# A change to a kernel

A Trainium2 kernel in Tile. Each change is traced through the code before it is run; then its result is given, and at the end why.

## The inputs

From the reference program:

~~~python
D_MODEL = 2048
BATCH = 1
SEQ = 256
DEPTH = 2
GRID_W = 64
CTX_LEN = 256
HEAD_DIM = 128
H_A = 4
WIN_H = 8
WIN_W = 16
H_B = 8
KV_B = 2
H_C = 4
DC = HEAD_DIM // 2
Q_BLOCK = 128
ROPE_THETA = 10000.0
EPS = 1e-6
A_W = H_A * HEAD_DIM
B_QW = H_B * HEAD_DIM
B_KW = KV_B * HEAD_DIM
C_W = H_C * HEAD_DIM
GATE_W = 3 * D_MODEL
SPLITS = (A_W, A_W, A_W, A_W, B_QW, B_KW, B_KW, B_QW, C_W, C_W, C_W, C_W, GATE_W)
N_IN = sum(SPLITS)
kernel_name = "hybrid_natten_gqa_diffattn_prefix_dit"
_drawn_inputs = setup_inputs
def setup_inputs(seed: int = 0) -> dict:
    key = jax.random.key(seed)
    ks = jax.random.split(key, 24)
    f32 = jnp.float32
    sd = D_MODEL ** -0.5
    def nrm(k, shape, s):
        return jax.random.normal(k, shape, f32) * s
    return {
        "x": nrm(ks[0], (BATCH, SEQ, D_MODEL), 1.0),
        "c": nrm(ks[1], (BATCH, D_MODEL), 1.0),
        "ctx": nrm(ks[2], (BATCH, CTX_LEN, D_MODEL), 1.0),
        "c_ctx": nrm(ks[3], (D_MODEL,), 1.0),
        "norm_w": 1.0 + nrm(ks[4], (DEPTH, D_MODEL), 0.02),
        "w_ada": nrm(ks[5], (DEPTH, D_MODEL, 3 * D_MODEL), 0.5 * sd),
        "b_ada": nrm(ks[6], (DEPTH, 3 * D_MODEL), 0.01),
        "w_in": nrm(ks[7], (DEPTH, D_MODEL, N_IN), sd),
        "b_gate": nrm(ks[8], (DEPTH, GATE_W), 0.01),
        "rpb": nrm(ks[9], (DEPTH, H_A, 2 * WIN_H - 1, 2 * WIN_W - 1), 0.02),
        "q_norm_w": 1.0 + nrm(ks[10], (DEPTH, HEAD_DIM), 0.02),
        "k_norm_w": 1.0 + nrm(ks[11], (DEPTH, HEAD_DIM), 0.02),
        "lam_q1": nrm(ks[12], (DEPTH, DC), 0.1),
        "lam_k1": nrm(ks[13], (DEPTH, DC), 0.1),
        "lam_q2": nrm(ks[14], (DEPTH, DC), 0.1),
        "lam_k2": nrm(ks[15], (DEPTH, DC), 0.1),
        "subln_w": 1.0 + nrm(ks[16], (DEPTH, HEAD_DIM), 0.02),
        "w_bo_a": nrm(ks[17], (DEPTH, A_W, D_MODEL), A_W ** -0.5),
        "w_bo_b": nrm(ks[18], (DEPTH, B_QW, D_MODEL), B_QW ** -0.5),
        "w_bo_c": nrm(ks[19], (DEPTH, C_W, D_MODEL), C_W ** -0.5),
        "w_out": nrm(ks[20], (DEPTH, D_MODEL, D_MODEL), sd),
        "final_norm_w": 1.0 + nrm(ks[21], (D_MODEL,), 0.02),
    }
def setup_inputs(seed=0):
    import zlib
    import numpy as np
    out = dict(_drawn_inputs(seed))
    spreads = {}
    factors = {'norm_w': 8.0,
     'b_ada': 8.0,
     'b_gate': 8.0,
     'rpb': 8.0,
     'q_norm_w': 8.0,
     'k_norm_w': 8.0,
     'lam_q1': 7.184,
     'lam_k1': 5.605,
     'lam_q2': 6.353,
     'lam_k2': 8.0,
     'subln_w': 8.0,
     'final_norm_w': 2.763}
    for name, (base, spread) in spreads.items():
        noise = np.random.default_rng([zlib.crc32(name.encode()), seed]).standard_normal(out[name].shape)
        drawn = base * np.exp(spread * noise) if base else spread * noise
        out[name] = __import__('jax').numpy.asarray(drawn.astype(out[name].dtype))
    for name, factor in factors.items():
        out[name] = (out[name] * factor).astype(out[name].dtype)
    return out
~~~

## The kernel

This version passes the check below. Parts that the changes do not touch are left out, as marked.

~~~python
import math
import numpy as np
import concourse.bacc as bacc
import concourse.bass as bass
import concourse.tile as tile
from concourse import mybir
from concourse.bass_utils import run_bass_kernel_spmd
from concourse.masks import make_identity
F32 = mybir.dt.float32
F32R = mybir.dt.float32r
AF = mybir.ActivationFunctionType
ALU = mybir.AluOpType
AX = mybir.AxisListType
P = 128
D = 2048
KT = D // P
T = 512
LAT = 256
DEPTH = 2
EPS = 1e-6
NEG = -1e30
GRID = 64
WIN_W = 16
AQ, AK, AV, AZ = 0, 512, 1024, 1536
BQ, BK, BV, BZ = 2048, 3072, 3328, 3584
CQ, CK, CV, CZ = 4608, 5120, 5632, 6144
GA, GB, GC = 6656, 8704, 10752
# ... lines 28 to 51 left out
JOBS = job_columns()
JOB_INDEX = {key: n for n, key in enumerate(JOBS)}
PARAM_COLS = {}
for _name, _width in (("norm_w", 16), ("b_ada", 48), ("b_gate", 48), ("q_norm", 1), ("k_norm", 1), ("subln", 1), ("final", 16)):
    PARAM_COLS[_name] = (sum(w for _, w in PARAM_COLS.values()), _width)
N_PARAM = sum(w for _, w in PARAM_COLS.values())
def rope_tables():
    pos = np.arange(LAT)
    row = (pos // GRID).astype(np.float32)
    col = (pos % GRID).astype(np.float32)
    def table(n):
        inv = np.float32(10000.0) ** (-np.arange(n, dtype=np.float32) / np.float32(n))
        ang = np.concatenate([row[:, None] * inv, col[:, None] * inv], axis=-1).astype(np.float32)
        return np.cos(ang).T.astype(np.float32), np.sin(ang).T.astype(np.float32)
# ... lines 66 to 73 left out
def window_mask():
    c = np.arange(GRID)
    start = np.clip(c - WIN_W // 2, 0, GRID - WIN_W)
    inside = (c[None] >= start[:, None]) & (c[None] < start[:, None] + WIN_W)
    m = np.where(inside, 0.0, NEG).astype(np.float32)
    return np.concatenate([m, m])
def pair_sum_selector():
    sel = np.zeros((P, 2), np.float32)
    for j in range(4):
        sel[32 * j, 0] = 1.0
        sel[32 * j + 1, 1] = 1.0
    return sel
class Stream:
    def __init__(self, free):
        self.clock = 0.0
        self.threads = []
        self.free = dict(free)
    def spawn(self, gen, delay=0.0):
        self.threads.append([self.clock + delay, None, gen])
    def ready(self, th):
        return th[1] is None or th[1]()
    def resume(self, th):
        try:
            got = next(th[2])
        except StopIteration:
            self.threads.remove(th)
            return
        delay, cond = got if isinstance(got, tuple) else (got, None)
        th[0], th[1] = self.clock + delay, cond
    def tick(self):
        for th in list(self.threads):
            if th[0] <= self.clock and self.ready(th):
                self.resume(th)
    def force(self, cond):
        while not cond():
            ready = [th for th in self.threads if self.ready(th)]
            assert ready, ("no thread can go on", self.free, [(t[2].__qualname__, t[2].gi_frame.f_lineno) for t in self.threads])
            th = min(ready, key=lambda t: t[0])
            self.clock = max(self.clock, th[0])
            self.resume(th)
    def need(self, **n):
        fits = lambda: all(self.free[k] >= v for k, v in n.items())
        while not fits():
            yield 0.0, fits
        self.take(**n)
    def take(self, **n):
        for k, v in n.items():
            self.free[k] -= v
            assert self.free[k] >= 0, k
    def give(self, **n):
        for k, v in n.items():
            self.free[k] += v
    def main_need(self, **n):
        self.force(lambda: all(self.free[k] >= v for k, v in n.items()))
        self.take(**n)
BUFS = {"v": 6, "qk": 6, "pt": 3, "p": 4, "n": 3, "e": 3, "f": 1}
BANKS = {"acc": 4, "s": 2, "t": 1, "o": 1}
AHEAD = 2
class Trunk:
    def __init__(self, tc, ins, out):
        self.tc, self.nc, self.i, self.out = tc, tc.nc, ins, out
        self.st = Stream({**BUFS, **BANKS, "x": 17, "norm": 1, "heads": 2})
    def open_pools(self, stack):
        tc = self.tc
        self.hp = stack.enter_context(tc.tile_pool(name="h", bufs=16))
        self.xp = stack.enter_context(tc.tile_pool(name="x", bufs=17))
        self.wp = stack.enter_context(tc.tile_pool(name="w", bufs=3))
        self.ap = stack.enter_context(tc.tile_pool(name="a", bufs=6))
        self.cp = stack.enter_context(tc.tile_pool(name="c", bufs=1))
        self.ps = stack.enter_context(tc.tile_pool(name="ps", bufs=1, space=bass.MemoryType.PSUM))
        self.dr = stack.enter_context(tc.tile_pool(name="dr", bufs=1, space=bass.MemoryType.DRAM))
        stack.enter_context(tc.manual_schedule())
    def buf(self, tag, name, shape=(P, T), dtype=F32):
        t = self.ap.tile(list(shape), dtype, tag=tag, bufs=BUFS[tag], name=name)
        return t
    def xt(self, name, dtype=F32):
        t = self.xp.tile([P, T], dtype, tag="x", name=name)
        return t
    def ht(self, name):
        t = self.hp.tile([P, 2, T], F32R, tag="h", name=name)
        return t
    def bank(self, name, tag="acc"):
        t = self.ps.tile([P, T], F32, tag=tag, bufs=BANKS[tag], name=name)
        return t
    def columns(self):
        t = self.ap.tile([P, 2], F32, tag="mz", bufs=6, name="mz")
        return t
    def split(self, hi, lo, src):
        self.nc.scalar.copy(hi, src)
        self.nc.vector.tensor_tensor(out=lo, in0=src, in1=hi.bitcast(F32), op=ALU.subtract)
    def mm(self, out, lhsT, rhs, start, stop):
        self.nc.tensor.matmul(out, lhsT=lhsT, rhs=rhs, start=start, stop=stop)
        n = rhs.shape[-1]
        if rhs.dtype == F32R:
            self.st.clock += max(213, 0.422 * n)
            if n == 256:
                self.st.clock -= 104
        else:
            self.st.clock += max(218, 1.68 * n)
    def mm_pairs(self, bank, steps, start, stop):
        for lh, _, r in steps:
            self.nc.tensor.matmul(bank.rearrange("p (a n) -> p a n", a=2), lhsT=lh, rhs=r, start=start, stop=False)
            self.st.clock += 216
            start = False
        yield
        for n, (_, ll, r) in enumerate(steps):
            self.mm(bank[:, LAT * n : LAT * n + LAT], ll, r[:, 0, :], False, stop and n == 1)
        yield
    def fold(self, bank, c0):
        t = self.buf("f", "fold", (P, LAT))
        o = LAT - c0
        self.nc.scalar.copy(t, bank[:, o : o + LAT])
        yield 700.0
        cs = slice(c0, c0 + LAT)
        self.nc.vector.tensor_tensor(out=bank[:, cs], in0=bank[:, cs], in1=t, op=ALU.add)
    def folded(self, bank, c0, then):
        yield from self.st.need(f=1)
        yield from self.fold(bank, c0)
        self.st.give(f=1)
        yield from then
    def mm3(self, out, lh, ll, rh, rl, start, stop):
        self.mm(out, lh, rh, start, False)
        self.mm(out, lh, rl, False, False)
        self.mm(out, ll, rh, False, stop)
    def load_block(self, c):
        c.raw = self.wp.tile(list(c.shape), F32, tag="raw", bufs=3, name="raw")
        self.nc.sync.dma_start(out=c.raw, in_=c.src)
        if c.pre is not None:
            c.pre()
    def split_high(self, c):
        c.w = self.wp.tile([P, 2] + list(c.shape[1:]), F32R, tag="wh", bufs=AHEAD + 1, name="wh")
        c.wh, c.wl = c.w[:, 0], c.w[:, 1]
        self.nc.scalar.copy(c.wh, c.raw)
    def split_low(self, c):
        self.nc.vector.tensor_tensor(out=c.wl, in0=c.raw, in1=c.wh.bitcast(F32), op=ALU.subtract)
    def stream(self, blocks):
        st = self.st
        n = len(blocks)
        done = {"load": 0, "high": 0, "low": 0}
        def upto(what, count):
            while done[what] < min(count, n):
                c = blocks[done[what]]
                done[what] += 1
                if what == "load":
                    self.load_block(c)
                elif what == "high":
                    upto("load", done[what])
                    self.split_high(c)
                else:
                    upto("high", done[what])
                    self.split_low(c)
        def cut(count, ahead=2):
            upto("low", count)
            upto("load", count + ahead)
        self.cut, self.cut_load = cut, lambda count: upto("load", count)
        self.start()
        for at, c in enumerate(blocks):
            c.n = at
            upto("low", at + 1)
            for step, _ in enumerate(c.body(c.w if c.both else c.wh, c.wl)):
                if not c.wave:
                    if step == 1:
                        upto("high", at + AHEAD + 1)
                    elif step == 4:
                        upto("low", at + AHEAD + 1)
                        upto("load", at + AHEAD + 4)
                st.tick()
        st.force(lambda: not st.threads)
    def constants(self):
        nc = self.nc
        c = self.cp
        self.ident = c.tile([P, P], F32, name="ident")
        make_identity(nc, self.ident)
        self.ones = c.tile([P, P], F32R, name="ones")
# ... lines 248 to 250 left out
        self.eps = c.tile([P, 1], F32, name="eps")
        nc.gpsimd.memset(self.eps, EPS)
        self.rope = c.tile([P, 4, LAT], F32, name="rope")
        self.mask = c.tile([P, GRID], F32, name="mask")
        self.sel = c.tile([P, 2], F32, name="sel")
        self.par = [c.tile([P, N_PARAM], F32, name=f"par{l}") for l in range(DEPTH)]
        self.one_b = c.tile([P, KT], F32, name="one_b")
        self.g = [c.tile([P, KT, 2], F32, name=f"g{l}") for l in range(DEPTH)]
        self.s = [c.tile([P, KT, 2], F32, name=f"s{l}") for l in range(DEPTH)]
        self.gate = [c.tile([P, KT, 2], F32, name=f"gate{l}") for l in range(DEPTH)]
        self.lam = [c.tile([P, 1], F32, name=f"lam{l}") for l in range(DEPTH)]
        self.part = c.tile([P, 64, 2, 2], F32, name="part")
    def par_col(self, l, name, n=0):
        at, _ = PARAM_COLS[name]
        return self.par[l][:, at + n : at + n + 1]
    def par_cols(self, l, name, a, b):
        at, _ = PARAM_COLS[name]
        return self.par[l][:, at + a : at + b]
    def scale_cols(self, l, name, f):
        cols = self.par_cols(l, name, 0, PARAM_COLS[name][1])
        self.nc.vector.tensor_scalar(out=cols, in0=cols, scalar1=f, scalar2=None, op0=ALU.mult)
    @staticmethod
    def lam_init(l):
        return 0.8 - 0.6 * math.exp(-0.3 * l)
    def late_constants(self):
# ... lines 276 to 281 left out
            yield 4000.0
            lv = self.buf("p", f"lv{l}", (P, 4, 64))
            lvs.append(lv)
            for j, n in enumerate(("lam_q1", "lam_k1", "lam_q2", "lam_k2")):
                nc.sync.dma_start(out=lv[:, j, :], in_=self.i[n][l : l + 1, :].to_broadcast([P, 64]))
        for l, lv in enumerate(lvs):
            yield 8000.0
            self.scale_cols(l, "b_gate", 0.5)
            self.scale_cols(l, "q_norm", P**-0.5)
            self.scale_cols(l, "subln", 0.5 * (1.0 - self.lam_init(l)))
            dots = self.cp.tile([P, 2], F32, name=f"ldot{l}")
            junk = self.buf("n", f"lj{l}", (P, 64))
            for j in range(2):
                nc.vector.scalar_tensor_tensor(out=junk, in0=lv[:, 2 * j, :], scalar=1.0, in1=lv[:, 2 * j + 1, :], op0=ALU.mult, op1=ALU.mult, accum_out=dots[:, j : j + 1])
            yield 3000.0
            ex = self.cp.tile([P, 2], F32, name=f"lexp{l}")
            nc.scalar.activation(ex, dots, AF.Exp)
            yield 3000.0
            nc.vector.tensor_tensor(out=self.lam[l], in0=ex[:, 0:1], in1=ex[:, 1:2], op=ALU.subtract)
            nc.vector.tensor_scalar(out=self.lam[l], in0=self.lam[l], scalar1=self.lam_init(l), scalar2=None, op0=ALU.add)
    def silu(self, out, x, th):
        nc = self.nc
        nc.scalar.activation(th, x, AF.Tanh, scale=0.5)
        nc.vector.tensor_scalar(out=th, in0=th, scalar1=0.5, scalar2=0.5, op0=ALU.mult, op1=ALU.add)
        nc.vector.tensor_tensor(out=out, in0=x, in1=th, op=ALU.mult)
    def silu_rows(self, vecs):
        nc = self.nc
        rows = {}
        for v in vecs:
            for half in range(2):
                r = rows[v, half] = self.buf("v", f"row{v}{half}", (P, 1024))
                nc.sync.dma_start(out=r, in_=self.i[("c_ctx", "c")[v]][0:1, 1024 * half : 1024 * half + 1024].to_broadcast([P, 1024]))
                yield 3000.0
        for r in rows.values():
            th = self.buf("qk", "rowt", (P, 1024))
            nc.scalar.activation(th, r, AF.Tanh, scale=0.5)
            yield 3000.0
            nc.vector.tensor_scalar(out=th, in0=th, scalar1=0.5, scalar2=0.5, op0=ALU.mult, op1=ALU.add)
            nc.vector.tensor_tensor(out=r, in0=r, in1=th, op=ALU.mult)
        return rows
    def ada_load(self, l, f, half):
        w = self.buf("qk", "wad", (P, 1024))
        self.nc.sync.dma_start(out=w, in_=self.i["w_ada_t"][l, f, half])
        return w
    def ada_dot(self, part, w, half, rows, vecs):
        for n, v in enumerate(vecs):
            junk = w if n == len(vecs) - 1 else self.buf("v", "junk", (P, 1024))
            self.nc.vector.scalar_tensor_tensor(out=junk, in0=w, scalar=1.0, in1=rows[v, half], op0=ALU.mult, op1=ALU.mult, accum_out=part[:, v, half : half + 1])
    def inv_sqrt_small(self, r, v):
        u = self.ap.tile([P, r.shape[-1]], F32, tag="ru", bufs=1, name="ru")
        for _ in self.inv_sqrt(r, v, u):
            pass
    def inv_sqrt(self, r, v, u):
        nc = self.nc
        I32 = mybir.dt.int32
        nc.vector.tensor_scalar(out=u.bitcast(I32), in0=v.bitcast(I32), scalar1=1, scalar2=None, op0=ALU.logical_shift_right)
        nc.vector.tensor_scalar(out=r.bitcast(I32), in0=u.bitcast(I32), scalar1=-1, scalar2=0x5F3759DF, op0=ALU.mult, op1=ALU.add)
        for _ in range(3):
            nc.vector.scalar_tensor_tensor(out=u, in0=r, scalar=-0.5, in1=r, op0=ALU.mult, op1=ALU.mult)
            nc.vector.tensor_tensor(out=u, in0=u, in1=v, op=ALU.mult)
            nc.vector.scalar_tensor_tensor(out=r, in0=u, scalar=1.5, in1=r, op0=ALU.add, op1=ALU.mult)
            yield
    def token_means(self, parts, tokens, tag):
        ms = self.bank("ms", tag)
        for t in tokens:
            for n, part in enumerate(parts):
                self.mm(ms[:, t : t + 1], part[:, P * t : P * t + P], self.ones[:, 0:1].bitcast(F32), n == 0, n == len(parts) - 1)
        return ms
    def mean_rows(self, sq, tag):
        parts = self.buf("n", "sqs", (P, 2, LAT), F32R)
        yield 600.0
        self.nc.scalar.copy(parts[:, 0], sq)
        yield 800.0
        self.nc.vector.tensor_tensor(out=parts[:, 1], in0=sq, in1=parts[:, 0].bitcast(F32), op=ALU.subtract)
        yield 800.0
        ms = self.bank("ms", tag)
        for n in range(2):
            self.mm(ms[:, :LAT], self.ones, parts[:, n], n == 0, n == 1)
        return ms
    def token_inverse(self, ms, tokens):
        n = slice(tokens[0], tokens[-1] + 1)
        v = self.ap.tile([P, 4], F32, tag="rv", bufs=1, name="rv")
        r = self.ap.tile([P, 4], F32, tag="rs", bufs=4, name="rs")
        for c, m in [(n, ms[:, n])] if not isinstance(ms, list) else [(slice(t, t + 1), ms[t][:, 0:1]) for t in tokens]:
            self.nc.vector.tensor_scalar(out=v[:, c], in0=m, scalar1=self.eps, scalar2=None, op0=ALU.add)
        self.inv_sqrt_small(r[:, n], v[:, n])
        return r
    def spread(self, r, tokens, tag):
        row = self.bank("row", tag)
        for t in tokens:
            self.mm(row[:, P * t : P * t + P], r[:, t : t + 1].to_broadcast([P, P]), self.ident, True, True)
        return row
    def token_rows(self, r, tokens, rstd, tag):
        row = self.spread(r, tokens, tag)
        cs = slice(P * tokens[0], P * tokens[-1] + P)
        self.nc.scalar.copy(rstd[:, cs], row[:, cs])
    def scale_x(self, kt, rstd, c0=0, c1=T):
        x = self.xs[kt][:, c0:c1]
        self.nc.vector.tensor_tensor(out=x, in0=x, in1=rstd[:, c0:c1], op=ALU.mult)
    def modulate(self, l, kt, c0=0, c1=T):
        nc = self.nc
        x = self.xs[kt]
        if c1 == T:
            self.h[kt] = self.ht(f"h{l}_{kt}")
        h = self.h[kt]
        hf = self.buf("e", "hf")
        for grp in range(c0 // LAT, c1 // LAT):
            cs = slice(LAT * grp, LAT * grp + LAT)
            nc.scalar.activation(hf[:, cs], x[:, cs], AF.Identity, bias=self.s[l][:, kt, grp : grp + 1], scale=self.g[l][:, kt, grp : grp + 1])
        nc.scalar.copy(h[:, 0, c0:c1], hf[:, c0:c1])
        self.hf[kt] = hf
    def modulate_low(self, kt, c0=0, c1=T):
        h = self.h[kt]
        self.nc.vector.tensor_tensor(out=h[:, 1, c0:c1], in0=self.hf[kt][:, c0:c1], in1=h[:, 0, c0:c1].bitcast(F32), op=ALU.subtract)
    def start(self):
# ... lines 397 to 417 left out
        sums = self.buf("n", "sums")
        def add(sq, first, last):
            for t in range(4):
                self.mm(ms[t][:, 0:1], sq[:, P * t : P * t + P], self.ones[:, 0:1].bitcast(F32), first, last)
        aside = (2, 5, 8)
        for kt in range(KT):
# ... lines 424 to 443 left out
    def load_mod(self):
        if self.mod_at < 4 * KT:
            kt, q = divmod(self.mod_at, 4)
            w = self.buf("qk" if self.mod_at % 2 else "v", "wss", (P, 4, 2 * P))
            self.nc.sync.dma_start(out=w, in_=self.i["w_mod"][kt, q])
            self.wss.append(w)
            self.mod_at += 1
    def ada_rows(self, kt, q):
        if kt >= KT:
            return
        if q == 0:
            self.rows = self.bank(f"ada{kt}", "t")
        w = self.wss.pop(0)
        for j in range(4):
            self.mm(self.rows[32 * j : 32 * j + 32, : 2 * P], self.sil[:, 4 * q + j, :], w[:, j, :], q == 0, q == 3)
        if q == 3:
            self.rowsb = self.buf("p", "rowsb", (P, 2 * P))
            self.nc.scalar.copy(self.rowsb, self.rows[:, : 2 * P])
    def ada_cols(self, kt):
        nc = self.nc
        col = self.bank(f"adac{kt}", "t")
        for j in range(2):
            self.mm(col[:, 2 * j : 2 * j + 2], self.rowsb[:, P * j : P * j + P], self.sel, True, True)
        nc.vector.tensor_scalar(out=self.g[0][:, kt, :], in0=col[:, 0:2], scalar1=self.one_b[:, kt : kt + 1], scalar2=self.par_col(0, "norm_w", kt), op0=ALU.add, op1=ALU.mult)
        nc.vector.tensor_scalar(out=self.s[0][:, kt, :], in0=col[:, 2:4], scalar1=self.par_col(0, "b_ada", kt), scalar2=None, op0=ALU.add)
    def wave_blocks(self, l):
        src = self.i["w_first"][l]
        st = self.st
        qs = slice(0, T) if l == 0 else slice(LAT, T)
        both = {}
        def rows(kt, j, wh, wl, cs=None):
            h, first, last = self.h[kt], kt == 0, kt == KT - 1
            if cs is None:
                cs = qs if j == 4 else slice(0, T)
            elif cs.start == 0:
                first = False
            c = slice(512 + P * (j - 4), 512 + P * (j - 3))
            self.mm3(self.wave[j][:, cs], wh[:, c], wl[:, c], h[:, 0, cs], h[:, 1, cs], first, last)
        def values(kt, tt, wh, wl):
            h, first, last = self.h[kt], kt == 0, kt == KT - 1
            t = slice(P * tt, P * tt + P)
            self.mm3(self.wave[tt], h[:, 0, t], h[:, 1, t], wh[:, 0:512], wl[:, 0:512], first, last)
        def between(kt, step):
            if l == 0:
# ... lines 488 to 513 left out
        def body(kt):
            def go(wh, wl):
                if kt == 0:
# ... lines 517 to 523 left out
                    else:
                        st.force(lambda: self.scaled[LAT])
                        self.cut(blocks[0].n + 3)
                if l == 1 and kt < 3:
                    both[kt] = wh, wl
                    for j in (4, 5, 6):
                        rows(kt, j, wh, wl, slice(LAT, T))
                        yield
                    for tt in (2, 3):
                        values(kt, tt, wh, wl)
                        yield
                    if kt == 2:
                        st.force(lambda: self.scaled[0])
                        for k in range(3):
                            for j in (5, 6):
                                rows(k, j, *both[k], slice(0, LAT))
                                yield
                            for tt in (0, 1):
# ... lines 542 to 548 left out
                if l == 0 and kt == 10:
                    st.spawn(self.late_constants())
                order = [(rows, 4), (rows, 5), (rows, 6)] + [(values, tt) for tt in range(4)]
                if kt == KT - 1:
                    order = order[3:4] + order[:3] + order[4:]
# ... lines 554 to 560 left out
        blocks = [Block(src[kt], (P, 896), body(kt)) for kt in range(KT)]
# ... lines 562 to 565 left out
        st = self.st
# ... lines 567 to 572 left out
            v["tiles"].append(self.buf("v", "v", (P, 1, 2, T), F32R))
# ... lines 574 to 590 left out
    def wave_value(self, acc, v, j):
        self.evac_split(acc, self.value_pair(v, j), (0, T))
        self.st.give(acc=1)
        v["done"] = len(v["tiles"]) == 4
        yield 0.0
    def value_pair(self, v, tt):
        per = 512 // v["width"]
        return v["tiles"][tt // per][:, tt % per]
    def job_blocks(self, key, l, cols, src, rhs, done):
        c0, c1 = cols
        box = {}
        def body(half):
            def go(wh, wl):
                if half == 0:
# ... lines 605 to 623 left out
    def in_blocks(self, l, key, cols, done):
        return self.job_blocks(key, l, cols, self.i["w_main"][l, JOB_INDEX[key]], lambda k: self.h[k], done)
# ... lines 626 to 649 left out
        blocks = [Block(src[n], (P, kk, width), body(n)) for n in range(nchunk)]
# ... lines 651 to 653 left out
    def evac_split(self, acc, dst, cols, scale=1.0):
        nc = self.nc
        c0, c1 = cols
        hi, lo = dst[:, 0, c0:c1], dst[:, 1, c0:c1]
        nc.scalar.activation(hi, acc[:, c0:c1], AF.Copy, scale=scale)
        nc.vector.scalar_tensor_tensor(out=lo, in0=acc[:, c0:c1], scalar=scale, in1=hi.bitcast(F32), op0=ALU.mult, op1=ALU.subtract)
    def new_values(self, width):
        return {"width": width, "tiles": [], "done": False, "heads": 0}
    def value(self, v, tt, part):
        per = 512 // v["width"]
        return v["tiles"][tt // per][:, tt % per, part, :]
# ... lines 665 to 670 left out
                v["tiles"].append(t)
# ... lines 672 to 679 left out
    def v_free(self, v):
        v["heads"] += 1
        if v["heads"] == (8 if v["width"] == 256 else 4):
            self.st.give(v=len(v["tiles"]))
    def rotate(self, x, t, table, half):
        nc = self.nc
        co, si = self.rope[:, table, :], self.rope[:, table + 1, :]
        for a in range(0, P, half):
            b = a + half if (a // half) % 2 == 0 else a - half
            nc.vector.tensor_tensor(out=t[b : b + half], in0=x[a : a + half], in1=si[a : a + half], op=ALU.mult)
            if a % 64:
                yield 500.0
        nc.vector.tensor_tensor(out=x, in0=x, in1=co, op=ALU.mult)
        nc.vector.tensor_tensor(out=x, in0=x, in1=t, op=ALU.add)
    def a_key(self, l, h, box):
        def done(acc):
            yield from self.st.need(qk=1)
            box["k"] = self.buf("qk", "ak", (P, 2, T), F32R)
            self.evac_split(acc, box["k"], (0, T))
            self.st.give(acc=1)
        return done
    def a_query(self, l, h, box, cols):
        def done(acc):
            yield from self.st.need(qk=1)
            q = self.buf("qk", "aq", (P, 2, T), F32R)
            self.evac_split(acc, q, cols, P**-0.5)
            self.st.give(acc=1)
            yield from self.st.need(e=1)
            self.bias[h] = self.bias_tile(l, h)
            self.start_head(l, "A", h, q, box.get("k", self.first_k), qk=2)
        return done
    def norm_rope(self, l, acc, cols, which, name, then):
        nc, st = self.nc, self.st
        c0, c1 = cols
        yield from st.need(norm=1)
        sq = self.buf("n", "bsq")
        nc.scalar.activation(sq[:, c0:c1], acc[:, c0:c1], AF.Square)
        x = self.buf("n", "bx")
        nc.scalar.mul(x[:, c0:c1], acc[:, c0:c1], self.par_col(l, which))
        st.give(acc=1)
        yield 1500.0
        yield from st.need(o=1)
        tokens = range(c0 // P, c1 // P)
        v = self.token_means([sq], tokens, "o")
        yield 1000.0
        r = self.token_inverse(v, tokens)
        yield 3500.0
        row = self.spread(r, tokens, "o")
        yield 1200.0
        nc.vector.tensor_tensor(out=x[:, c0:c1], in0=x[:, c0:c1], in1=row[:, c0:c1], op=ALU.mult)
        st.give(o=1)
        t = self.buf("n", "brot")
        yield from self.rotate(x[:, LAT:T], t[:, :LAT], 0, 64)
        yield from st.need(qk=1)
        yield 2500.0
        dst = self.buf("qk", name, (P, 2, T), F32R)
        nc.scalar.copy(dst[:, 0, c0:c1], x[:, c0:c1])
        yield 800.0
        nc.vector.tensor_tensor(out=dst[:, 1, c0:c1], in0=x[:, c0:c1], in1=dst[:, 0, c0:c1].bitcast(F32), op=ALU.subtract)
        st.give(norm=1)
        then(dst)
    def b_rope(self, l, acc, cols, then):
        nc, st = self.nc, self.st
        c0, c1 = cols
        yield from st.need(norm=1)
        sq = self.buf("n", "bsq")
        nc.scalar.activation(sq[:, c0:c1], acc[:, c0:c1], AF.Square)
        x = self.buf("n", "bx")
        nc.scalar.mul(x[:, c0:c1], acc[:, c0:c1], self.par_col(l, "q_norm"))
        st.give(acc=1)
        yield 1600.0
        yield from st.need(o=1)
        ms = self.token_means([sq], range(c0 // P, c1 // P), "o")
        yield 1500.0
        n = slice(c0 // P, c1 // P)
        rs = self.ap.tile([P, 4], F32, tag="rs", bufs=4, name="rs")
        v = self.ap.tile([P, 4], F32, tag="rv", bufs=1, name="rv")
# ... lines 757 to 760 left out
        st.give(o=1)
        yield from st.need(qk=1)
        dst = self.buf("qk", "bq", (P, 2, T), F32R)
        nc.scalar.copy(dst[:, 0, c0:c1], x[:, c0:c1])
        self.inv_sqrt_small(rs[:, n], v[:, n])
        nc.vector.tensor_tensor(out=dst[:, 1, c0:c1], in0=x[:, c0:c1], in1=dst[:, 0, c0:c1].bitcast(F32), op=ALU.subtract)
        st.give(norm=1)
        then(dst, rs)
    def c_rope(self, acc, cols, scale, then):
        c0, c1 = cols
        st = self.st
        yield from st.need(norm=1)
        x = self.buf("n", "cx")
        self.nc.scalar.activation(x[:, c0:c1], acc[:, c0:c1], AF.Copy, scale=scale)
        st.give(acc=1)
        yield 1000.0
        t = self.buf("n", "crot")
        yield from self.rotate(x[:, LAT:T], t[:, :LAT], 2, 32)
        yield from then(x)
        st.give(norm=1)
    def c_key(self, box):
        def then(x):
            yield from self.st.need(qk=1)
            k = self.buf("qk", "ck", (P, 2, T), F32R)
            self.nc.scalar.copy(k[:, 0, :], x)
            yield 700.0
            self.nc.vector.tensor_tensor(out=k[:, 1, :], in0=x, in1=k[:, 0, :].bitcast(F32), op=ALU.subtract)
            box["k"] = k
        return lambda acc: self.c_rope(acc, (0, T), 1.0, then)
    def c_query(self, l, h, box, cols):
        c0, c1 = cols
        def then(x):
            yield from self.st.need(qk=1)
            q = self.buf("qk", "cq", (P, 2, T), F32R)
            self.nc.scalar.copy(q[:, 0, c0:c1], x[:, c0:c1])
            yield 700.0
            self.nc.vector.tensor_tensor(out=q[:, 1, c0:c1], in0=x[:, c0:c1], in1=q[:, 0, c0:c1].bitcast(F32), op=ALU.subtract)
            self.start_head(l, "C", h, q, box["k"], qk=2)
        return lambda acc: self.c_rope(acc, cols, 0.125, then)
    def bias_tile(self, l, head):
        nc = self.nc
        rpb = self.i["rpb"]
        b = self.buf("e", f"bias{head}", (P, 2, 4, GRID))
        for t in range(2):
            for rr in range(2):
                at = (l * 4 + head) * GRID * 465 + (7 - (2 * t + rr)) * 31 + 15
                nc.sync.dma_start(out=b[64 * rr : 64 * rr + 64, t], in_=bass.AP(rpb.tensor, rpb.offset + at, [[464, GRID], [31, 4], [1, GRID]]))
        return b
    def mask_bias(self, b):
        for t in range(2):
            self.nc.vector.tensor_tensor(out=b[:, t], in0=b[:, t], in1=self.mask[:, None, :].to_broadcast([P, 4, GRID]), op=ALU.add)
    def start_head(self, l, kind, h, q, k, qk, rs=None):
        n = {"A": h, "B": 4 + h, "C": 12 + h}[kind]
        self.st.spawn(self.attend(l, kind, h, n, q, k, self.vals[kind], qk, rs), 4000.0)
    def attend(self, l, kind, h, n, q, k, v, qk, rs):
        nc, st = self.nc, self.st
        yield from st.need(heads=1, x=1)
        o = self.xt(f"o{l}_{n}")
        self.o[n] = o
# ... lines 820 to 824 left out
        groups = ((LAT, 4), (0, 2)) if l == 0 else ((LAT, 4),)
        box = {"left": len(groups)}
        for n_group, (c0, nkt) in enumerate(groups):
            st.spawn(self.group(l, kind, q, k, v, d0, o, bias, rs, c0, nkt, box), 2500.0 * n_group)
        yield 0.0, lambda: box["left"] == 0
        st.give(heads=1, qk=qk)
        if bias is not None:
            st.give(e=1)
        self.v_free(v)
    def group(self, l, kind, q, k, v, d0, o, bias, rs, c0, nkt, outer):
        nc, st = self.nc, self.st
        yield from st.need(pt=2 if nkt == 4 else 1)
        if nkt == 4:
            pth = self.buf("pt", "pth", (P, nkt, 256), F32R)
# ... lines 839 to 843 left out
        for t in range(2):
            st.spawn(self.unit(l, kind, q, k, c0, nkt, t, bias, rs, pth, ptl, box), 1200.0 * t)
        yield 0.0, lambda: box["left"] == 0
        yield 1800.0, lambda: v["done"]
        yield from st.need(o=1)
        op = self.bank("op", "o")
        for kt in range(nkt):
            vh, vl = self.value(v, kt, 0)[:, d0 : d0 + P], self.value(v, kt, 1)[:, d0 : d0 + P]
            self.mm3(op[:, :256], vh, vl, pth[:, kt, :], ptl[:, kt, :], kt == 0, kt == nkt - 1)
        st.give(pt=2 if nkt == 4 else 1)
# ... lines 854 to 858 left out
        else:
            yield from st.need(norm=1)
            sq = self.buf("n", "osq", (P, LAT))
            nc.scalar.activation(sq, op[:, :256], AF.Square)
# ... lines 863 to 874 left out
    def unit(self, l, kind, q, k, c0, nkt, t, bias, rs, pth, ptl, box):
        nc, st = self.nc, self.st
        nk = nkt * P
        qc = slice(c0 + P * t, c0 + P * t + P)
        maps = [slice(0, 64), slice(64, P)] if kind == "C" else [slice(0, P)]
        n = len(maps)
        yield from st.need(s=n, p=n)
        soft = []
        banks = [self.bank("s", "s") for _ in maps]
        for first, second in ((0, 0), (0, 1), (1, 0)):
            for s, m in zip(banks, maps):
                self.mm(s[:, :nk], q[m, first, qc], k[m, second, :nk], first + second == 0, first == 1)
        if n == 2:
            st.clock -= 3 * 0.422 * nk
# ... lines 889 to 904 left out
        st.give(s=n)
# ... lines 906 to 912 left out
            nc.vector.tensor_scalar(out=p1[:, :nk], in0=p1[:, :nk], scalar1=z1, scalar2=self.lam[l], op0=ALU.mult, op1=ALU.mult)
            nc.vector.scalar_tensor_tensor(out=p[:, :nk], in0=p[:, :nk], scalar=z, in1=p1[:, :nk], op0=ALU.mult, op1=ALU.subtract)
        yield 2600.0 if n == 1 else 3000.0
        yield from st.need(t=1)
        tp = self.bank("tp", "t")
        for kt in range(nkt):
            nc.tensor.transpose(tp[:, P * kt : P * kt + P], p[:, P * kt : P * kt + P], self.ident)
            st.clock += 108
        st.give(p=n)
        tpv = tp[:, :nk].rearrange("p (k q) -> p k q", q=P)
        hi, lo = pth[:, :, P * t : P * t + P], ptl[:, :, P * t : P * t + P]
        nc.scalar.copy(hi, tpv)
        yield 1200.0
        nc.vector.tensor_tensor(out=lo, in0=tpv, in1=hi.bitcast(F32), op=ALU.subtract)
        yield 1200.0
        st.give(t=1)
        box["left"] -= 1
    def gate_blocks(self, l, d, j):
        c0, c1 = (0, T) if l == 0 else (LAT, T)
        nc, st = self.nc, self.st
        def done(acc):
            yield from st.need(e=1)
            th = self.buf("e", "th")
            nc.scalar.activation(th[:, c0:c1], acc[:, c0:c1], AF.Tanh, bias=self.par_col(l, "b_gate", 16 * j + d), scale=0.5)
            yield 1500.0
            nc.sync.dma_start(out=self.spill[l][d, :, j, c0:c1], in_=th[:, c0:c1])
            st.give(acc=1)
            yield 1000.0
            st.give(e=1)
        return self.in_blocks(l, (("ga", "gb", "gc")[j], d), (c0, c1), done)
    def dots(self, todo, window, finish):
        st = self.st
        yield from st.need(v=5, qk=6)
        rows = yield from self.silu_rows(sorted({v for t in todo for v in t[3]}))
        halves = [(n, l, f, vecs, half) for n, l, f, vecs in todo for half in range(2)]
        loaded = []
        for at in range(len(halves)):
            while len(loaded) < min(at + 3, len(halves)):
                n, l, f, vecs, half = halves[len(loaded)]
                loaded.append(self.ada_load(l, f, half))
            n, l, f, vecs, half = halves[at]
            self.ada_dot(self.part[:, n], loaded[at], half, rows, vecs)
            loaded[at] = None
            yield window * len(vecs) / sum(len(h[3]) for h in halves)
        st.give(v=5, qk=6)
        finish()
    def both(self, c):
        return c[:, :, None].to_broadcast([P, KT, 2])
    def dots_first(self):
        nc, p = self.nc, self.part
        nc.vector.tensor_tensor(out=p[:, 0:48, :, 0], in0=p[:, 0:48, :, 0], in1=p[:, 0:48, :, 1], op=ALU.add)
        b0, b1 = self.par_cols(0, "b_ada", 0, 48), self.par_cols(1, "b_ada", 0, 48)
        for l, out, n, b, f in ((0, self.gate[0], 0, b0[:, 32:48], 0.5), (1, self.s[1], 16, b1[:, 0:16], None), (1, self.g[1], 32, b1[:, 16:32], 1.0)):
            nc.vector.tensor_tensor(out=out, in0=p[:, n : n + KT, :, 0], in1=self.both(b), op=ALU.add)
            if f is not None:
                nc.vector.tensor_scalar(out=out, in0=out, scalar1=f, scalar2=None, op0=ALU.mult if l == 0 else ALU.add)
        nc.vector.tensor_tensor(out=self.g[1], in0=self.g[1], in1=self.both(self.par_cols(1, "norm_w", 0, KT)), op=ALU.mult)
    def dots_second(self):
        nc, p, gate = self.nc, self.part, self.gate[1][:, :, 1]
        nc.vector.tensor_tensor(out=p[:, 48:64, 1, 0], in0=p[:, 48:64, 1, 0], in1=p[:, 48:64, 1, 1], op=ALU.add)
        nc.vector.tensor_tensor(out=gate, in0=p[:, 48:64, 1, 0], in1=self.par_cols(1, "b_ada", 32, 48), op=ALU.add)
        nc.vector.tensor_scalar(out=gate, in0=gate, scalar1=0.5, scalar2=None, op0=ALU.mult)
    def z_blocks(self, l, i):
        nc, st = self.nc, self.st
        c0, c1 = (0, T) if l == 0 else (LAT, T)
        def done(acc):
            yield 0.0, lambda: self.o[i] is not None
            yield from st.need(e=1, x=1)
            if l == 0 and i % 2 == 0:
                tag = "pt" if i < 4 else "v"
                yield from st.need(**{tag: 1})
                self.pair[i // 2] = self.buf(tag, f"ogl{l}_{i}", (P, 2, T), F32R)
            th = self.buf("e", "zt")
            th = th[:, c0:c1]
            nc.scalar.activation(th, acc[:, c0:c1], AF.Tanh, scale=0.5)
            yield 900.0
            nc.vector.scalar_tensor_tensor(out=th, in0=th, scalar=1.0, in1=acc[:, c0:c1], op0=ALU.add, op1=ALU.mult)
            st.give(acc=1)
            nc.vector.tensor_tensor(out=th, in0=th, in1=self.o[i][:, c0:c1], op=ALU.mult)
            hi = self.xt(f"ogh{l}_{i}", F32R)
            if l == 0:
                lo = self.pair[i // 2][:, i % 2, :]
                self.og[i] = (hi, lo)
            else:
                both = hi.rearrange("p (a n) -> p a n", a=2)
                hi, lo = both[:, 0], both[:, 1]
            nc.scalar.copy(hi, th)
            yield 1500.0 if i < KT - 1 else 500.0
            nc.vector.tensor_tensor(out=lo, in0=th, in1=hi.bitcast(F32), op=ALU.subtract)
            if l == 1:
                self.og[i] = both
            self.ready.add(i)
            st.give(e=1, x=1)
        return self.in_blocks(l, ("z", i), (c0, c1), done)
    def merge_blocks(self, l, d):
        nc, st = self.nc, self.st
        c0, c1 = (0, T) if l == 0 else (LAT, T)
        src = self.i["w_bo"][l, d]
        box = {}
        def pre():
            box["th"] = []
            for j in range(3):
                if j != 1:
                    w = self.buf("qk", "thl", (P, 2, T))
                    nc.sync.dma_start(out=w[:, : 2 - j // 2, c0:c1], in_=self.spill[l][d, :, j : j + 2 - j // 2, c0:c1])
                    box["th"] += [w[:, 0, c0:c1], w[:, 1, c0:c1]]
        def evac(j, acc):
            th = box["th"]
            nc.vector.scalar_tensor_tensor(out=th[j], in0=th[j], scalar=1.0, in1=acc[:, c0:c1], op0=ALU.add, op1=ALU.mult)
            st.give(acc=1)
            if j:
                nc.vector.tensor_tensor(out=th[0], in0=th[0], in1=th[j], op=ALU.add)
            if j == 2:
                y = self.ht(f"y{l}_{d}")
                nc.scalar.copy(y[:, 0, c0:c1], th[0])
                yield 800.0 if d < KT - 1 else 300.0
                nc.vector.tensor_tensor(out=y[:, 1, c0:c1], in0=th[0], in1=y[:, 0, c0:c1].bitcast(F32), op=ALU.subtract)
                self.y[d] = y
            yield 0.0
        bounds = (range(0, 4), range(4, 12), range(12, 16))
        def body(half):
            def go(wh, wl):
                for k in range(8 * half, 8 * half + 8, 1 if l == 0 else 2):
                    j = 0 if k < 4 else 1 if k < 12 else 2
                    b = bounds[j]
                    if k == b[0]:
                        st.main_need(acc=1)
                        box["acc"] = self.bank(f"bo{l}_{d}_{j}")
                    st.force(lambda: k in self.ready)
                    if l == 0:
                        self.mm3(box["acc"], wh[:, k % 8, :], wl[:, k % 8, :], *self.og[k], k == b[0], k == b[-1])
                        yield
                    else:
                        st.force(lambda: k + 1 in self.ready)
                        yield from self.mm_pairs(box["acc"], [(wh[:, (k + i) % 8, :], wl[:, (k + i) % 8, :], self.og[k + i]) for i in range(2)], k == b[0], k == b[-2])
                    if b[-1] in (k, k + 1 if l else k):
                        e = evac(j, box["acc"])
                        st.spawn(e if l == 0 else self.folded(box["acc"], LAT, e))
                if d == KT - 1 and half == 1:
                    st.give(x=16)
                    if l == 0:
                        st.give(v=6, pt=2)
            return go
        return [Block(src[half], (P, 8, P), body(half), pre if half == 0 else None) for half in range(2)]
    def project_blocks(self, l, d, c0, c1):
        nc, st = self.nc, self.st
        box = {}
        def pre():
            xo = self.buf("p", "xo")
            src = self.i["x_t"][d][:, c0:c1] if l == 0 else self.x1[d]
            nc.sync.dma_start(out=xo[:, c0:c1], in_=src)
            box["xo"] = xo
        def done(acc):
# ... lines 1066 to 1084 left out
            if d == KT - 1:
# ... lines 1086 to 1095 left out
                else:
# ... lines 1097 to 1099 left out
                    for k in range(3):
                        if c0:
                            yield 0.0, lambda: self.last_read >= k
                        self.modulate(1, k, c0, c1)
                        if c0:
# ... lines 1105 to 1113 left out
        def rhs(k):
            st.force(lambda: self.y[k] is not None)
            if l == 0 and d == KT - 1 and c0 == 0:
                self.last_read = k
            return self.y[k]
        blocks = self.job_blocks(("wo", d), l, (c0, c1), self.i["w_out"][l, d], rhs, done)
        blocks[0].pre = pre
        return blocks
    def reset(self, l):
        self.o, self.og, self.y, self.pair, self.ready = [None] * 16, [None] * 16, [None] * 16, [None] * 8, set()
    def layer_blocks(self, l):
        qcols = (0, T) if l == 0 else (LAT, T)
        gates = [(d, j) for d in range(KT) for j in range(3)]
        fill = {"A": 1, "B": 1, "C": 1} if l == 0 else {"A": 3, "B": 3, "C": 3}
        blocks = []
        def filler(kind):
            for _ in range(fill[kind]):
                blocks.extend(self.gate_blocks(l, *gates.pop(0)))
        blocks += self.wave_blocks(l)
        blocks[0].first = lambda: self.reset(l)
        for h in range(1, 4):
            filler("A")
            box = {}
            if h > 1:
                blocks += self.in_blocks(l, ("ak", h), (0, T), self.a_key(l, h, box))
            blocks += self.in_blocks(l, ("aq", h), qcols, self.a_query(l, h, box, qcols))
        filler("A")
        blocks += self.v_blocks(l, self.i["w_bv"][l], 4, 256)
        keys = [{}, {}]
        def b_key(g):
            def then(dst):
                keys[g]["k"] = dst
            return lambda acc: self.norm_rope(l, acc, (0, T), "k_norm", "bk", then)
        def b_query(h):
            def then(dst, rs):
                self.start_head(l, "B", h, dst, keys[h // 4]["k"], 2 if h % 4 == 3 else 1, rs)
            return lambda acc: self.b_rope(l, acc, qcols, then)
        for h in range(8):
            if h % 4 == 0:
                blocks += self.in_blocks(l, ("bk", h // 4), (0, T), b_key(h // 4))
            blocks += self.in_blocks(l, ("bq", h), qcols, b_query(h))
            filler("B")
        blocks += self.v_blocks(l, self.i["w_cv"][l], 8, 512)
        for h in range(4):
            box = {}
            blocks += self.in_blocks(l, ("ck", h), (0, T), self.c_key(box))
            blocks += self.in_blocks(l, ("cq", h), qcols, self.c_query(l, h, box, qcols))
            filler("C")
        n = len(blocks)
        for d, j in gates:
            blocks += self.gate_blocks(l, d, j)
        if l == 0:
            window = 10350.0 * (len(gates) + 2.5)
            todo = [(f, 0, 32 + f, (0, 1)) for f in range(KT)] + [(16 + f, 1, f, (0, 1)) for f in range(32)]
            blocks[n].first = lambda: self.st.spawn(self.dots(todo, window, self.dots_first))
        for i in range(16):
            blocks += self.z_blocks(l, i)
        for d in range(KT):
            blocks += self.merge_blocks(l, d)
        cut = KT - 2 if l == 0 else 0
        pieces = [(d, 0, T) for d in range(cut)] + [(d, LAT, T) for d in range(cut, KT)]
        if l == 0:
            pieces += [(d, 0, LAT) for d in range(cut, KT)]
        for d, c0, c1 in pieces:
            blocks += self.project_blocks(l, d, c0, c1)
            if l == 1 and d == 1:
                blocks[-4:] = [blocks[n] for n in (-4, -2, -3, -1)]
            if l == 0 and d == 0:
                late = [(48 + f, 1, 32 + f, (1,)) for f in range(KT)]
                blocks[-2].first = lambda: self.st.spawn(self.dots(late, 120000.0, self.dots_second))
        return blocks
    def run(self):
        nc = self.nc
        self.constants()
        self.h, self.hf = [None] * KT, [None] * KT
        self.vals, self.bias = {}, {}
        self.scaled = {0: False, LAT: False}
        self.last_read = -1
        self.x1 = self.dr.tile([KT, P, LAT], F32, name="x1")
        self.spill = [self.dr.tile([KT, P, 3, T], F32, name=f"spill{l}") for l in range(DEPTH)]
        self.stream(self.layer_blocks(0) + self.layer_blocks(1))
        at = 0
        for n in (1, 1, 2, 4, 4, 4):
            y = self.buf("v", "y", (P, 4, LAT))
            for j in range(n):
                nc.vector.tensor_tensor(out=y[:, j], in0=self.xs[at + j][:, LAT:T], in1=self.rstd[:, LAT:T], op=ALU.mult)
            nc.sync.dma_start(out=self.out[at : at + n].rearrange("k p t -> p k t"), in_=y[:, :n])
            at += n
class Block:
    def __init__(self, src, shape, go, pre=None):
        self.src, self.shape, self.go, self.pre, self.first, self.wave, self.both = src, shape, go, pre, None, False, False
    def body(self, wh, wl):
        if self.first is not None:
            self.first()
        yield from self.go(wh, wl)
def layouts(a):
    f = {}
    tok = np.concatenate([a["ctx"][0], a["x"][0]], axis=0)
    f["x_t"] = np.ascontiguousarray(tok.T).reshape(KT, P, T)
    f["c"] = np.ascontiguousarray(a["c"])
    f["c_ctx"] = np.ascontiguousarray(a["c_ctx"])[None]
    f["c_cols"] = np.ascontiguousarray(np.stack([a["c_ctx"].reshape(KT, P), a["c"][0].reshape(KT, P)], -1).transpose(1, 0, 2))
    w = a["w_in"]
    first = np.concatenate([w[:, :, AV : AV + 512], w[:, :, AQ : AQ + P], w[:, :, AK : AK + 2 * P]], axis=2)
    f["w_first"] = first.reshape(DEPTH, KT, P, 896)
    main = np.empty((DEPTH, len(JOBS), 2, P, 8, P), np.float32)
    for key, c in JOBS.items():
        main[:, JOB_INDEX[key]] = w[:, :, c : c + P].reshape(DEPTH, 2, 8, P, P).transpose(0, 1, 3, 2, 4)
# ... lines 1222 to 1224 left out
    def tiles(m):
        return np.ascontiguousarray(m.reshape(DEPTH, 2, 8, P, KT, P).transpose(0, 4, 1, 3, 2, 5))
# ... lines 1227 to 1243 left out
def kernel(**inputs):
# ... lines 1245 to 1247 left out
    ins = {n: nc.dram_tensor(n, v.shape, mybir.dt.from_np(v.dtype), kind="ExternalInput").ap() for n, v in arrays.items()}
    out = nc.dram_tensor("out", (KT, P, LAT), F32, kind="ExternalOutput").ap()
# ... lines 1250 to 1257 left out
~~~

## The check

Each version is built for the chip and then run in the instruction-level simulator with its race detector on. The run must end, and the outputs must be finite and agree with the reference within bounds. A version can fail by a data race, a semaphore race, a deadlock, NaN or inf, wrong values, a read of memory that it has not written, or a refusal by the build. The simulator fills memory that was never written with NaN and refuses most reads of bytes that still belong to an earlier tile. Tile gives a tile its slot at its first write; tiles of one tag take their slots in the order in which the code first writes them, while other ready work may be reordered; a deadlock over slots is found when the kernel is built.

## Change 1, to the kernel above

~~~diff
--- before.py
+++ after.py
@@ -309,7 +309,7 @@
         rows = {}
         for v in vecs:
             for half in range(2):
-                r = rows[v, half] = self.buf("v", f"row{v}{half}", (P, 1024))
+                r = rows[v, half] = self.buf("qk", f"row{v}{half}", (P, 1024))
                 nc.sync.dma_start(out=r, in_=self.i[("c_ctx", "c")[v]][0:1, 1024 * half : 1024 * half + 1024].to_broadcast([P, 1024]))
                 yield 3000.0
         for r in rows.values():
@@ -325,7 +325,7 @@
         return w
     def ada_dot(self, part, w, half, rows, vecs):
         for n, v in enumerate(vecs):
-            junk = w if n == len(vecs) - 1 else self.buf("v", "junk", (P, 1024))
+            junk = w if n == len(vecs) - 1 else self.buf("p", "junk", (P, 1024), mybir.dt.bfloat16)
             self.nc.vector.scalar_tensor_tensor(out=junk, in0=w, scalar=1.0, in1=rows[v, half], op0=ALU.mult, op1=ALU.mult, accum_out=part[:, v, half : half + 1])
     def inv_sqrt_small(self, r, v):
         u = self.ap.tile([P, r.shape[-1]], F32, tag="ru", bufs=1, name="ru")
@@ -940,21 +940,24 @@
             yield 1000.0
             st.give(e=1)
         return self.in_blocks(l, (("ga", "gb", "gc")[j], d), (c0, c1), done)
-    def dots(self, todo, window, finish):
+    def dots(self, todo, windows, finish):
         st = self.st
-        yield from st.need(v=5, qk=6)
+        yield from st.need(p=1, qk=6)
         rows = yield from self.silu_rows(sorted({v for t in todo for v in t[3]}))
         halves = [(n, l, f, vecs, half) for n, l, f, vecs in todo for half in range(2)]
         loaded = []
+        total, spent = sum(len(h[3]) for h in halves), 0
         for at in range(len(halves)):
-            while len(loaded) < min(at + 3, len(halves)):
+            while len(loaded) < min(at + 2, len(halves)):
                 n, l, f, vecs, half = halves[len(loaded)]
                 loaded.append(self.ada_load(l, f, half))
             n, l, f, vecs, half = halves[at]
             self.ada_dot(self.part[:, n], loaded[at], half, rows, vecs)
             loaded[at] = None
-            yield window * len(vecs) / sum(len(h[3]) for h in halves)
-        st.give(v=5, qk=6)
+            share, window = windows[0] if spent < windows[0][0] * total else windows[-1]
+            spent += len(vecs)
+            yield window * len(vecs) / (share * total)
+        st.give(p=1, qk=6)
         finish()
     def both(self, c):
         return c[:, :, None].to_broadcast([P, KT, 2])
@@ -1010,6 +1013,7 @@
         src = self.i["w_bo"][l, d]
         box = {}
         def pre():
+            st.force(lambda: st.free["qk"] == BUFS["qk"])
             box["th"] = []
             for j in range(3):
                 if j != 1:
@@ -1163,9 +1167,9 @@
         for d, j in gates:
             blocks += self.gate_blocks(l, d, j)
         if l == 0:
-            window = 10350.0 * (len(gates) + 2.5)
+            windows = ((0.78, 10350.0 * (len(gates) - 5)), (0.22, 10350.0 * 10))
             todo = [(f, 0, 32 + f, (0, 1)) for f in range(KT)] + [(16 + f, 1, f, (0, 1)) for f in range(32)]
-            blocks[n].first = lambda: self.st.spawn(self.dots(todo, window, self.dots_first))
+            blocks[n].first = lambda: self.st.spawn(self.dots(todo, windows, self.dots_first))
         for i in range(16):
             blocks += self.z_blocks(l, i)
         for d in range(KT):
@@ -1180,7 +1184,7 @@
                 blocks[-4:] = [blocks[n] for n in (-4, -2, -3, -1)]
             if l == 0 and d == 0:
                 late = [(48 + f, 1, 32 + f, (1,)) for f in range(KT)]
-                blocks[-2].first = lambda: self.st.spawn(self.dots(late, 120000.0, self.dots_second))
+                blocks[-2].first = lambda: self.st.spawn(self.dots(late, ((1.0, 120000.0),), self.dots_second))
         return blocks
     def run(self):
         nc = self.nc
~~~

### Trace

1. Hunks in order.
 - `silu_rows`: the row tiles move from tag `v` to tag `qk`, shape (P, 1024) F32.
 - `ada_dot`: the spare output moves from `v` to tag `p` and becomes bfloat16.
 - `dots`: takes `p=1, qk=6` instead of `v=5, qk=6`, loads 2 ahead instead of 3, and paces by a list of (share, window).
 - `merge_blocks.pre`: adds a `force` until the `qk` count is whole.
 - `layer_blocks`: two callers pass tuples of windows.

2. Tile sizes. `qk` holds (P, 2, 512) F32, 4096 bytes per partition; a row of 1024 F32 is 4096. `p` has 2048-byte members, such as `xo` (P, 512) F32; 1024 bfloat16 elements are 2048 bytes. No slot grows.

3. Does `silu_rows` fit in six `qk` slots? First call: vecs (0, 1), two halves, so 4 rows. `rowt` 0 takes slot 5 and `rowt` 1 slot 6. `rowt` 2 needs the slot of `rowt` 0, whose last reader, `in0=r, in1=th`, was emitted two trips earlier. `rowt` 3 follows `rowt` 1. The rows stay live while short tiles turn over. The old code had the same pattern in `v`: 4 rows held while a `junk` was drawn for each of 96 halves, so slots need not go round in strict order. The late call has 2 rows and peaks at 4.

4. The loop of `dots`, first call: 48 entries, 96 halves, 4 rows live. at=0 loads halves 0 and 1, making 6 tiles. `ada_dot` 0 is then emitted. at=1 loads half 2, which waits for dot 0, emitted earlier on VectorE. At at=50 half 51 takes the slot of half 49, whose dot was emitted at at=49. At at=95 nothing more is loaded. With the old lead of 3 the total would have been 7; `at + 2` closes that. For its slot each DMA waits on earlier vector work, so no cycle arises within this loop.

5. The spare tile in `p`. For vecs (0, 1) one bfloat16 tile is drawn per half, and one `p` is reserved. Units take `p` through `need`. `xo` takes `p` without counting, but its `pre` comes in project blocks, loaded after every merge `pre`; the new `force` makes the first `dots` finish before those. The late call has vecs (1,), so `junk = w` and no `p` tile is written.

6. Does a bfloat16 `out` spoil the sum? Only context halves (n=0) use it, and nothing reads `junk`. The result used is `accum_out=part[:, v, half : half + 1]`, in F32 `part`. The Trainium skill's VectorE page gives FP32 internal compute, and its page on DVE operands names the accumulator as a resource separate from a stage's output. The stored rounding therefore need not enter the sum. Whether a builder check objects to a narrow main output beside an F32 accumulator is not stated by the Trainium skill; the accumulated destination itself stays F32. A small doubt remains.

7. Operand legality: `w` and the rows are SBUF F32 from partition 0, the output is SBUF at partition 0, so both inputs share a quadrant. No PSUM is touched.

8. Pacing. Layer 0 has 48 gates and fillers use 4 + 8 + 4 = 16, leaving 32. Windows are 10350·27 for share 0.78 and 103500 for 0.22. `total` is 192. `spent` is 0 on trip 0; at 150 ≥ 149.76 the second pair applies. The sum is about 37 job times, so the thread reaches into the z blocks. For `((1.0, 120000.0),)`, `spent` stays below `total` on all 32 late trips. Unpacking is sound, and pacing alters only emission time.

9. Late finish: who reads `part` results? `dots_first` writes `gate[0]`, `s[1]` and `g[1]`, used from layer 0 projection on (partly left out). Every project block follows all merge blocks in load order, and each merge `pre` first runs `st.force(lambda: st.free["qk"] == BUFS["qk"])`. `dots` runs `st.give(p=1, qk=6)` and `finish()` in the same resume, so the writes are emitted before any project body. That closes it.

10. Can the new `force` stall? It runs from `load_block`, called by `upto` in the main loop; `cut` reaches only wave blocks in the printed calls. In layer 0, `pre` of merge 0 is reached with a lead of 6 blocks, late in z. `dots` has only time waits once it holds its counts, and needs nothing from main. Its start needs the C heads to end; their queries and keys were issued before the gates, and heads wait on counted banks and tiles that other threads return. A z thread waits for `o[i]` before taking `e` and `x`, then returns them. No head waits on a later block.

11. Is equality with 6 reachable rather than overshot? B: 2 keys + 8 queries taken, and heads return 6·1 + 2·2 = 10. C: 8 taken, 8 returned. A beyond the wave: 2 keys and 3 queries taken, 3 heads return 6; the wave's own takes are left out, and the balance needs 3 taken with 2 returned for head 0, matching its `P` + `2 * P` columns of q and k. The old `need(qk=6)` already required at least 6. An excess is not shown by any printed line.

12. `thl` tiles use `qk` uncounted. With the first `dots`, the `force` now keeps them apart. With the late call, evac 15 may still be pending when it spawns. Rows are emitted at 0 and 3000, `rowt` at 6000; evac stands earlier in the thread list and ends 300 later. At most two `thl` per open merge beside two rows leaves room, and the evac is emitted before the first `rowt`. No queue cycle follows.

13. Freed `v`: z pairs for i ≥ 4 take `v` by `need`, six in all, and merges return `v=6`. With `dots` no longer holding 5, those waits only shorten. Nothing in `dots` writes `v` any more.

14. No printed line gives a fault. The riskiest access is the tightened set of 4 rows plus 2 `wad` tiles in `qk`, closed by `min(at + 2, len(halves))` together with the `force` in `pre`. Residual doubts are the narrow output beside the accumulator and the unseen wave counts. The forecast is a pass.

Verdict before the run: it passes the check (chance of passing: 82 in 100).

### Result

The version passed the check.

## Why change 1 passed

A near version deadlocked:

~~~text
DeadlockException: Deadlock detected!
Tile wad_9802 (needed by I-9803, InstDMACopy from kernel.py::324) is waiting for a slot of tag 'qk' of pool 'a' (bufs=6); all of that tag's slots are held by row00_6671, row01_6692, row10_6711, row11_6734, thl_9775, thl_9777.
If the tiles on a line above must be live at the same time, raise bufs= for their tag or give some of them another tag.
  line 1253, in kernel: with tile.TileContext(nc) as tc, ExitStack() as stack:
~~~

From that version to this one:

~~~diff
--- before.py
+++ after.py
@@ -1014,4 +1014,5 @@
         box = {}
         def pre():
+            st.force(lambda: st.free["qk"] == BUFS["qk"])
             box["th"] = []
             for j in range(3):
@@ -1167,5 +1168,5 @@
             blocks += self.gate_blocks(l, d, j)
         if l == 0:
-            windows = ((0.78, 10350.0 * len(gates)), (0.22, 10900.0 * 11))
+            windows = ((0.78, 10350.0 * (len(gates) - 5)), (0.22, 10350.0 * 10))
             todo = [(f, 0, 32 + f, (0, 1)) for f in range(KT)] + [(16 + f, 1, f, (0, 1)) for f in range(32)]
             blocks[n].first = lambda: self.st.spawn(self.dots(todo, windows, self.dots_first))
~~~

The tightest place is tag `qk` while the first `dots` runs. Four row tiles stay live and `min(at + 2, len(halves))` keeps two `wad` tiles beside them: 4 + 2 = 6, the whole of `BUFS["qk"]`. `merge_blocks.pre` also draws two `thl` tiles from `qk`, with no `need`, so the count alone cannot keep them out.

The near version ran into exactly that. Its message lists `row00_6671`, `row01_6692`, `row10_6711`, `row11_6734`, `thl_9775` and `thl_9777` as holders, with `wad_9802` waiting. The rows still have dots to serve; the `thl` tiles are read only by the merge's `evac`, likely issued after that load.

Here `st.force(lambda: st.free["qk"] == BUFS["qk"])` stands before the first `thl`. `dots` holds all six counts until `st.give(p=1, qk=6)`, after its last dot, so its loads come first. The shorter windows, 27 + 10 = 37 job times against about 32 + 11.6 = 43.6 before, let it end ahead of the merges at 32 + 16 = 48 jobs, less the load lead. By the code the force is the guarantee and the windows the pacing; either edit alone is not run. The deciding rule, that a tile waits when all its tag's slots are held, is in the message.

On a chip. No chip run of this version is shown, and a pass in the simulator leaves that open.

The trace in hindsight. The forecast was right. Step 12 decided it, with step 4's count of 4 + 2 tiles: "the `force` now keeps them apart" is what the near version lacked. Step 10 is false in "with a lead of 6 blocks": `upto("load", at + AHEAD + 4)` loads a count of at + 6, so the last index is at + 5, five ahead.

The result settles step 6's doubt about the bfloat16 output beside the F32 accumulator for this build and simulator, and step 11's doubt, which rested on left-out wave lines: the count does come back to exactly 6. Step 12's late-call timing was estimated from yields; the pass shows no deadlock there.

To carry over. When tiles held for a long time move to a tag, list every `buf` of that tag that takes no `need`, such as `thl` here, and find the line that keeps it from being drawn until the long holder has given its count back.
